# A change to a kernel

A Trainium2 kernel in raw Bass. Each change is traced through the code before it is run; then its result is given, and at the end why.

## The inputs

From the reference program:

~~~python
D_MODEL = 1024
BATCH = 1
SEQ = 256
DEPTH = 2
CHUNK = 64
N_BRANCH = 4
W_BRANCH = 512
LRU_HEADS = 8
LRU_BLOCK = W_BRANCH // LRU_HEADS
LRU_CONV = 4
LRU_C = 8.0
SWA_HEADS = 8
SWA_KV_HEADS = 2
SWA_HEAD_DIM = W_BRANCH // SWA_HEADS
SWA_WINDOW = 128
SWA_PREV_CHUNKS = SWA_WINDOW // CHUNK - 1
ROPE_THETA = 10000.0
MLSTM_HEADS = 4
MLSTM_HEAD_DIM = W_BRANCH // MLSTM_HEADS
CONV_WIDTH = 31
D_FF = 2816
FFN_RESIDUAL = 0.5
PLE_DIM = 256
N_NORMS = 4
LN_EPS = 1e-5
DEEPNORM_ALPHA = (2 * DEPTH) ** 0.25
DEEPNORM_BETA = (8 * DEPTH) ** -0.25
MASK_VALUE = -1e30
_COLS = (W_BRANCH, W_BRANCH,
         SWA_HEADS * SWA_HEAD_DIM, SWA_KV_HEADS * SWA_HEAD_DIM, SWA_KV_HEADS * SWA_HEAD_DIM,
         W_BRANCH, W_BRANCH, W_BRANCH, W_BRANCH, MLSTM_HEADS, MLSTM_HEADS,
         W_BRANCH, W_BRANCH,
         N_BRANCH * D_MODEL)
SPLIT_POINTS = tuple(int(c) for c in np.cumsum(_COLS)[:-1])
N_IN = int(sum(_COLS))
MLSTM_F_COL = SPLIT_POINTS[9]
~~~

The reference program's inputs, by name, type and shape:

~~~text
x: float32 [1, 256, 1024]
p: float32 [2, 1, 256, 256]
ln_g: float32 [2, 4, 1024]
ln_b: float32 [2, 4, 1024]
ffn_w_in: float32 [2, 2, 1024, 5632]
ffn_w_out: float32 [2, 2, 2816, 1024]
w_in: float32 [2, 1024, 8968]
b_in: float32 [2, 8968]
conv_w: float32 [2, 4, 512]
conv_b: float32 [2, 512]
w_rg: float32 [2, 2, 8, 64, 64]
b_rg: float32 [2, 2, 512]
lru_lambda: float32 [2, 512]
sinks: float32 [2, 8]
dw_w: float32 [2, 31, 512]
dw_b: float32 [2, 512]
cln_g: float32 [2, 512]
cln_b: float32 [2, 512]
w_br: float32 [2, 4, 512, 1024]
w_out: float32 [2, 1024, 1024]
ple_w: float32 [2, 256, 1024]
ple_gate_w: float32 [2, 1024, 1024]
ple_gate_b: float32 [2, 1024]
~~~

## The kernel

This version passes the check below. Parts that the changes do not touch are left out, as marked.

~~~python
from contextlib import ExitStack
import numpy as np
import concourse.bass as bass
from concourse import mybir
F32 = mybir.dt.float32
F32R = mybir.dt.float32r
ALU = mybir.AluOpType
ACT = mybir.ActivationFunctionType
AX_X = mybir.AxisListType.X
P = 128
DEPTH = 2
T = 256
TT = T // P
D = 1024
KD = D // P
DFF = 2816
NFF = DFF // 256
W = 512
KW = W // P
NB = 4
L = 64
NCH = T // L
PAD = L
TAPS = 31
LTAPS = 4
HEADS_C = 4
ALPHA = float((2 * DEPTH) ** 0.25)
EPS = 1e-5
MASKED = -1e30
RING = 4
RAWS = 3
HIDS = 3
SLOT = 2048
A_X, A_Y, B_Q, B_K, B_V = 0, 512, 1024, 1536, 1664
C_Q, C_K, C_V, C_O, C_I, C_F = 1792, 2304, 2816, 3328, 3840, 3844
D_A, D_G, GATES = 3848, 4360, 4872
N_IN = 8968
GROUPS = [C_V, D_G, D_A, A_X, A_Y, C_Q, C_K, C_O, B_Q, "kv"]
ORDER = [0, 2, 1, 3]
STEP_SLOT = (0, 1, 0, 1)
CONV_OPS = TAPS * KW
BY_TOKENS = [(0, 0), (0, 1), (1, 0), (1, 1)]
BY_COLUMNS = [(0, 0), (1, 0), (0, 1), (1, 1)]
FFN_CHUNKS = 3 * NFF
AT_FFN1 = 0
AT_IN = AT_FFN1 + FFN_CHUNKS
AT_STEP = AT_IN + 2 * len(GROUPS) - 1
AT_OUT = AT_STEP + 3 * 2 * NB
AT_FFN2 = AT_OUT + 4
AT_PW = AT_FFN2 + FFN_CHUNKS
AT_PG = AT_PW + 1
CHUNKS = AT_PG + 4
AT_BQ = (AT_IN + 16, AT_IN + 17)
PC_IN = 0
PC_Q2 = 70
PC_CW, PC_CB, PC_RG, PC_LAM = 74, 90, 94, 102
PC_DB, PC_CG, PC_CLB = 106, 110, 114
ROWS0 = 118
PC_DW = ROWS0
PC_G = PC_DW + TAPS * KW
PC_B = PC_G + 32
PCN = PC_B + 32
K_ID, K_TRI, K_ROT, K_COS, K_SIN, K_SEL, K_ONE = 0, 128, 256, 384, 640, 896, 1408
K_N = K_ONE + 256
def bias_col(off):
    return PC_IN + (off // P if off < C_I else 30 + (off - D_A) // P)
def gu_at(j):
    return 0 if j == 0 else 28 if j == NFF - 1 else 3 * j - 1
def wo_at(j):
    return 3 * j + 4 if j < NFF - 3 else 22 + j
def gate_chunk(s, kk):
    return AT_STEP + (3 * s if s < 7 else 20) + kk
def branch_chunk(s):
    return AT_STEP + (3 * s + 2 if s < 6 else 16 + s)
# ... lines 75 to 92 left out
def build(nc, x, p, ln_g, ln_b, ffn_w_in, ffn_w_out, w_in, b_in, conv_w, conv_b, w_rg, b_rg,
# ... lines 94 to 96 left out
    with ctx:
        def sb(name, shape, dt=F32):
            return ctx.enter_context(nc.sbuf_tensor(name, shape, dt))
        def sem(name):
            return ctx.enter_context(nc.semaphore(name))
# ... lines 102 to 104 left out
        xtok = sb("xtok", [P, TT, D])
# ... lines 106 to 119 left out
        S = sb("S", [P, 8, 1024])
# ... lines 121 to 150 left out
        def s4(i):
            return S[:, i, :].rearrange("p (m t) -> p m t", m=KW)
# ... lines 153 to 161 left out
        PT = S[:, 4:6, :].rearrange("p a (h j) -> p a h j", h=8)
# ... lines 163 to 168 left out
        ps = ctx.enter_context(nc.psum_tensor("ps", [P, 8, 512], F32))
        ident = kc[:, K_ID:K_ID + P]
        def heads_read(a, u):
            return a.rearrange("p (k u m d) -> p u k m d", u=2, m=4, d=64)[:, u]
        def heads_paired(a, u):
            return a.rearrange("p (k m u d) -> p u k m d", u=2, m=4, d=64)[:, u]
# ... lines 175 to 189 left out
        chunk_used = sem("chunk_used")
# ... lines 191 to 243 left out
        pg_done = sem("pg_done")
# ... lines 245 to 282 left out
        z_made = sem("z_made")
        zs_made = sem("zs_made")
# ... lines 285 to 288 left out
        def _(sp):
# ... lines 290 to 312 left out
            def tiles(w, k0, kn, c0, cn):
                return w.rearrange("(k p) n -> p k n", p=P)[:, k0:k0 + kn, c0:c0 + cn]
            def ffn(c0, l, f):
                win = ffn_w_in[l, f].rearrange("(k p) (u n) -> p k u n", p=P, u=2)
                wout = ffn_w_out[l, f].rearrange("(k p) n -> p k n", p=P)
                for j in range(NFF):
                    for kk in range(2):
                        chunk(c0 + gu_at(j) + kk, win[:, 4 * kk:4 * kk + 4, :, 256 * j:256 * j + 256], (4, 2, 256))
                        if c0 + gu_at(j) + kk == 0:
                            sp.dma_start(xtok[:, 1, :], x[0, P:T, :]).then_inc(x_in[1], 16)
                    if 1 <= j < NFF - 2:
                        chunk(c0 + wo_at(j - 1), wout[:, 2 * j - 2:2 * j, :], (2, 1024))
                for j in range(NFF - 3, NFF):
                    chunk(c0 + wo_at(j), wout[:, 2 * j:2 * j + 2, :], (2, 1024))
            sp.dma_start(kc[:, K_ID:K_ID + P], consts[:, K_ID:K_ID + P]).then_inc(ident_in, 16)
            sp.dma_start(xtok[:, 0, :], x[0, 0:P, :]).then_inc(x_in[0], 16)
            for l in range(DEPTH):
                base = l * CHUNKS
# ... lines 331 to 360 left out
                for cg in range(2):
                    for kk in range(2):
                        chunk(c, tiles(ple_gate_w[l], 4 * kk, 4, cg * W, W), (4, W))
                        c += 1
            sp.wait_ge(xtok_made, 16 * DEPTH - 2)
            sp.dma_start(out[0, 0:P, :], xtok[:, 0, :]).then_inc(out_done, 16)
            for h in range(2):
                sp.wait_ge(xtok_made, 16 * DEPTH - 1 + h)
                sp.dma_start(out[0, P:T, W * h:W * h + W], xtok[:, 1, W * h:W * h + W]).then_inc(out_done, 16)
            sp.wait_ge(out_done, 48)
        @block.gpsimd
        def _(pool):
            step = [0]
            def link(ins):
                step[0] += 1
                ins.then_inc(pool_step, 1)
                pool.wait_ge(pool_step, step[0])
            def load_gb(l, i):
                for dst, src in ((g_bc, ln_g), (b_bc, ln_b)):
                    pool.dma_start(dst[:, :], src[l, i:i + 1, :].to_broadcast([P, D])).then_inc(gb_in, 16)
            def load_layer(l):
                for par in range(2):
                    a = 64 * par
                    pool.dma_start(
                        wbd[a:a + 64, :, a:a + 64],
                        w_rg[l].rearrange("g (m q) i j -> q i (g m) j", q=2)[par]).then_inc(lay_in, 16)
                pool.dma_start(wif[:, :, :], w_in[l].rearrange("(k p) n -> p k n", p=P)[:, :, C_I:C_I + 8]).then_inc(lay_in, 16)
                pool.dma_start(bif[:, :], b_in[l:l + 1, C_I:C_I + 8].to_broadcast([P, 8])).then_inc(lay_in, 16)
                pool.dma_start(cvb[:, :], b_in[l:l + 1, C_V:C_V + W].to_broadcast([P, W])).then_inc(lay_in, 16)
                pool.dma_start(snk[:, :], sinks[l:l + 1, :].to_broadcast([P, 8])).then_inc(lay_in, 16)
# ... lines 391 to 396 left out
                def row(tile, a, n, src):
                    pool.dma_start(prow[a:a + n, tile, :], src.rearrange("(r c) -> r c", c=P)).then_inc(rows_in[l], 16)
# ... lines 399 to 439 left out
        def _(act):
            made = [0]
            step = [0]
            def link(ins):
                step[0] += 1
                ins.then_inc(act_step, 1)
                act.wait_ge(act_step, step[0])
            def hi(c, paired=False):
                slot, source = c % RING, c % RAWS
                act.wait_ge(raw_full[source], 32 * ((c + 1) // RAWS))
                if c >= RING:
                    act.wait_ge(chunk_used, c - RING + 1)
                if paired:
                    nc.scalar.copy(heads_paired(whi[:, slot, :], 0), heads_read(raw[:, source, :], 0))
                    nc.scalar.copy(heads_paired(whi[:, slot, :], 1), heads_read(raw[:, source, :], 1)).then_inc(whi_made, 1)
                else:
                    nc.scalar.copy(whi[:, slot, :], raw[:, source, :]).then_inc(whi_made, 1)
            def his(upto):
                while made[0] < min(upto, DEPTH * CHUNKS):
                    hi(made[0], paired=made[0] % CHUNKS in AT_BQ)
                    made[0] += 1
            def ffn(c0, n0, middle=None):
                for j in range(NFF):
# ... lines 463 to 472 left out
                    if j == 0:
                        act.wait_ge(chunk_used, g + 2)
                        nc.scalar.activation(sil[:, 1, :], ps[:, 1, 0:256], ACT.Silu).then_inc(silu_made, 1)
                    else:
# ... lines 477 to 488 left out
            def split_x(n, t):
                for g in range(2):
                    act.wait_ge(xhat_T, 4 * n + 2 * t + g + 1)
                    half_x = ps[:, 2 + 2 * t + g, :].rearrange("p (k t) -> p k t", k=4)
                    nc.scalar.copy(xhi[:, 4 * g:4 * g + 4, P * t:P * t + P], half_x).then_inc(xhi_made, 1)
            def evac(l, dst, func, col, bank, signal, tiles=KW):
                for m in range(tiles):
                    ins = nc.scalar.activation(dst[:, m, :], ps[:, bank + m // 2, 256 * (m % 2):256 * (m % 2) + 256],
                                               func, bias=pc[:, l, col + m:col + m + 1])
                ins.then_inc(signal, 1)
            def flat(bank, n):
                return ps[:, bank:bank + n, :].rearrange("p a b -> p (a b)")
            def head(i):
                act.wait_ge(head_in[i], 32)
                nc.scalar.copy(whi[:, i // 2, 1024 * (i % 2):1024 * (i % 2) + 1024],
                               raw[:, i // 2, 1024 * (i % 2):1024 * (i % 2) + 1024]).then_inc(whi_made if i % 2 else head_hi, 1)
# ... lines 505 to 509 left out
            for l in range(DEPTH):
# ... lines 511 to 518 left out
                if l == 0:
                    act.wait_ge(pc_made, DEPTH)
                if l == 0:
                    act.wait_ge(lam_abs, 1)
                    nc.scalar.activation(spt[:, 1, :], spt[:, 0, :], ACT.Exp, scale=-1.0).then_inc(lam_exp, 1)
                def group(g):
                    his(base + AT_IN + 2 * g + RING + 1)
                    act.wait_ge(chunk_used, base + AT_IN + 2 * g + 2)
                    his(base + AT_IN + 2 * g + RING + 2)
                group(0)
                act.wait_ge(if_raw, l + 1)
                nc.scalar.copy(ifr[:, :], ps[0:8, 6, 0:256]).then_inc(ifr_made, 1)
                group(1)
                evac(l, sg, ACT.Sigmoid, bias_col(D_G), 2, sgd_made)
                group(2)
                act.wait_ge(f_abs, l + 1)
# ... lines 535 to 543 left out
                act.wait_ge(rg_done, l + 1)
                evac(l, s4(3), ACT.Sigmoid, PC_RG, 4, gates_made)
                evac(l, s4(4), ACT.Sigmoid, PC_RG + 4, 6, gates_made)
                act.wait_ge(gates_made, 2 * l + 2)
                act.wait_ge(lam_made, 1)
# ... lines 549 to 563 left out
                group(7)
                evac(l, s4(3), ACT.Sigmoid, bias_col(C_O), 2, co_made)
                group(8)
                act.wait_ge(kq_done, l + 1)
                evac(l, qraw, ACT.Identity, PC_Q2, 0, bq_made)
                act.wait_ge(chunk_used, base + AT_STEP)
                his(base + AT_STEP + RING)
                nc.scalar.activation(qraw[:, KW, :], ps[:, 2, 0:256], ACT.Identity,
# ... lines 572 to 574 left out
                for s in range(8):
# ... lines 576 to 584 left out
                    if s == 6:
# ... lines 586 to 592 left out
                        ins.then_inc(bD_made, 1)
                        act.wait_ge(bD_made, l + 1)
                        nc.scalar.copy(bhi[:, 1, :, :], s4(1)).then_inc(bhi_made, 1)
                    act.wait_ge(chunk_used, base + gate_chunk(s, 1) + 1)
                    his(base + gate_chunk(s, 1) + RING + 1)
                    if s == 0:
                        act.wait_ge(hc_T, l + 1)
                    elif s < 7:
                        act.wait_ge(prod_made, 8 * l + s)
                    if s < 7:
                        evac(l, sg, ACT.Sigmoid, bias_col(GATES + n * D + (s % 2) * W), 0, sig_made)
                    else:
                        evac(l, s4(4), ACT.Sigmoid, bias_col(GATES + n * D + (s % 2) * W), 4, sig_made)
                    if s == 0:
                        act.wait_ge(bC_made, l + 1)
                        nc.scalar.copy(bhi[:, 1, :, :], s4(3)).then_inc(bhi_made, 1)
                    if s == 3:
                        act.wait_ge(p_T, l + 1)
                        for pr in range(2):
                            ins = nc.scalar.copy(S[:, 4 + pr, :], flat(4 + 2 * pr, 2))
                        ins.then_inc(pt_made, 1)
                    if s == 5:
                        act.wait_ge(d_made, l + 1)
                        nc.scalar.activation(s4(1), yc, ACT.Square).then_inc(dsq_made, 1)
                for h in range(2):
                    act.wait_ge(prod_made, 8 * l + 7 + h)
                    nc.scalar.copy(xhi[:, 4 * h:4 * h + 4, :], merged[:, 4 * h:4 * h + 4, :]).then_inc(mhi_made, 1)
                    his(base + AT_OUT + 3 + h)
                his(base + AT_FFN2 + 2)
                split_x(4 * l + 2, 0)
                his(base + AT_FFN2 + 4)
                split_x(4 * l + 2, 1)
                def embed():
                    act.wait_ge(pT_made, l + 1)
                    nc.scalar.copy(phi, S[:, 3, 512:1024].rearrange("p (k t) -> p k t", k=2)).then_inc(phi_made, 1)
                ffn(base + AT_FFN2, (2 * l + 1) * NFF, embed)
                his(base + AT_PW + 2)
                split_x(4 * l + 3, 0)
                his(base + CHUNKS)
                split_x(4 * l + 3, 1)
                for a, (t, c) in enumerate(BY_TOKENS):
                    if a == 2:
                        his(base + CHUNKS + 2)
                    if a == 3 and l + 1 < DEPTH:
                        split_x(4 * l + 4, 0)
                    act.wait_ge(z_made, 4 * l + a + 1)
                    z = S[:, 5 + t, W * c:W * c + W]
                    nc.scalar.activation(z, z, ACT.Sigmoid).then_inc(zs_made, 1)
                if l + 1 < DEPTH:
                    his(base + CHUNKS + 4)
                    split_x(4 * l + 4, 1)
        @block.vector
        def _(dve):
            made = [0]
            step = [0]
            def link(ins):
                step[0] += 1
                ins.then_inc(vec_step, 1)
                dve.wait_ge(vec_step, step[0])
            def lo(c, paired=False):
                slot, source = c % RING, c % RAWS
                dve.wait_ge(whi_made, c + 1)
                if paired:
                    for u in range(2):
                        ins = nc.vector.tensor_tensor(heads_paired(wlo[:, slot, :], u), heads_read(raw[:, source, :], u),
                                                      heads_paired(whi[:, slot, :], u).bitcast(F32), ALU.subtract)
                    ins.then_inc(wlo_made, 1)
                    return
                nc.vector.tensor_tensor(wlo[:, slot, :], raw[:, source, :], whi[:, slot, :].bitcast(F32),
                                        ALU.subtract).then_inc(wlo_made, 1)
            def los(upto):
                while made[0] < min(upto, DEPTH * CHUNKS):
                    lo(made[0], paired=made[0] % CHUNKS in AT_BQ)
                    made[0] += 1
            def ffn(c0, n0, middle=None):
                def product(n, q):
                    if n > 0:
                        dve.wait_ge(hlo_made, n)
                    dve.wait_ge(silu_made, 2 * n + q + 1)
                    nc.vector.scalar_tensor_tensor(hf[:, q, :], sil[:, q, :], 0.5, ps[:, q, 256:512],
                                                   ALU.mult, ALU.mult).then_inc(h_made, 1)
                def sums(n, q, g):
                    if q == 0:
                        dve.wait_ge(gate0_done, n + 1)
                    else:
                        dve.wait_ge(chunk_used, g + 2)
                    nc.vector.tensor_reduce(S[:, 0:2, 512 + 256 * q:768 + 256 * q],
                                            ps[:, 2 * q:2 * q + 2, :].rearrange("p u (h t) -> p u t h", h=2),
                                            AX_X, ALU.add).then_inc(gsum_made, 1)
                def product_of_sums(n, q):
                    dve.wait_ge(hlo_made, n)
                    dve.wait_ge(gsum_made, 2 * (n - n0 // NFF) - 1 + q)
                    dve.wait_ge(silu_made, 2 * n + q + 1)
                    nc.vector.scalar_tensor_tensor(hf[:, q, :], sil[:, q, :], 0.5, usum[:, q, :],
                                                   ALU.mult, ALU.mult).then_inc(h_made, 1)
                for j in range(NFF):
# ... lines 689 to 694 left out
                    else:
                        for q in range(2):
                            sums(n, q, g)
                            product_of_sums(n, q)
                    if j == 0 and middle is not None:
                        middle()
                    dve.wait_ge(hhi_made, n + 1)
# ... lines 702 to 705 left out
            def low_x(n, t):
                for g in range(2):
                    dve.wait_ge(xhi_made, 4 * n + 2 * t + g + 1)
                    cols = slice(P * t, P * t + P)
                    nc.vector.tensor_tensor(xlo[:, 4 * g:4 * g + 4, cols],
                                            ps[:, 2 + 2 * t + g, :].rearrange("p (k t) -> p k t", k=4),
                                            xhi[:, 4 * g:4 * g + 4, cols].bitcast(F32), ALU.subtract).then_inc(xlo_made, 1)
            def half_of(a, t, c):
                return a[:, t, W * c:W * c + W]
            def norm(l, i, quarters, following, middle=None):
                nn = 4 * l + i
                last = nn == 4 * DEPTH - 1
                if nn == 0:
                    for t in range(TT):
                        dve.wait_ge(x_in[t], 16)
                else:
                    dve.wait_ge(xtok_made, 4 * nn)
                def normalise(t):
                    dve.wait_ge(gb_in, 32 * (nn + 1))
                    dve.wait_ge(var_made, 2 * nn + t + 1)
                    for c in range(2):
                        ins = nc.vector.scalar_tensor_tensor(half_of(r, t, c), half_of(r, t, c), mv[:, t, 0:1],
                                                             g_bc[:, W * c:W * c + W], ALU.subtract, ALU.mult)
                        link(ins)
                    dve.wait_ge(rstd_made, 2 * nn + t + 1)
                    for c in range(2):
                        nc.vector.scalar_tensor_tensor(half_of(xtok, t, c), half_of(r, t, c), rstd[:, t:t + 1],
                                                       b_bc[:, W * c:W * c + W], ALU.mult,
                                                       ALU.add).then_inc(xtok_made, 1)
                for a, (t, c, make) in enumerate(quarters):
                    make()
                    ins = nc.vector.bn_stats(stats[:, t, c, :], half_of(r, t, c))
                    if c == 1:
                        link(ins)
                        nc.vector.bn_aggr(mv[:, t, :], stats[:, t, :, :].rearrange("p a b -> p (a b)")).then_inc(var_made, 1)
                        normalise(t)
                        if last or (i == 3 and t == 0):
                            continue
                        los(following + 2 + t + (i == 2 and t == 1))
                        low_x(nn + 1, t)
                los(following + 4)
            def residual(t, c, acc):
                link(nc.vector.scalar_tensor_tensor(half_of(r, t, c), half_of(xtok, t, c), ALPHA, acc,
                                                    ALU.mult, ALU.add))
            def ffn_quarters(n, last_chunk):
                def make(a, t, c):
                    if a < 3:
                        dve.wait_ge(down_done, 3 * n + a + 1)
                    else:
                        dve.wait_ge(chunk_used, last_chunk + 1)
                    residual(t, c, ps[:, 4 + 2 * t + c, :])
                return [(t, c, lambda a=a, t=t, c=c: make(a, t, c)) for a, (t, c) in enumerate(BY_TOKENS)]
            def log1p(t, s, e, q, pl, between=None):
                link(nc.vector.tensor_scalar(s, e, 2.0, None, ALU.add))
                link(nc.vector.reciprocal(q, s))
                link(nc.vector.tensor_tensor(s, e, q, ALU.mult))
                link(nc.vector.tensor_tensor(q, s, s, ALU.mult))
                link(nc.vector.tensor_scalar(pl, q, 1.0 / 15, None, ALU.mult))
                if between is not None:
                    between()
                for k in (13, 11, 9, 7, 5, 3):
                    link(nc.vector.scalar_tensor_tensor(pl, pl, 1.0 / k, q, ALU.add, ALU.mult))
                link(nc.vector.scalar_tensor_tensor(t, pl, 1.0, s, ALU.add, ALU.mult))
            conv_at = [0]
            def conv_taps(l, n):
                for _ in range(min(n, CONV_OPS - conv_at[0])):
# ... lines 772 to 774 left out
                    if k == 0:
                        ins = nc.vector.tensor_scalar(yc[:, m, :], src, w, pc[:, l, PC_DB + m:PC_DB + m + 1],
                                                      ALU.mult, ALU.add)
                    else:
                        dve.wait_ge(conv_step, CONV_OPS * l + conv_at[0] - KW + 1)
                        ins = nc.vector.scalar_tensor_tensor(yc[:, m, :], src, w, yc[:, m, :], ALU.mult, ALU.add)
                    ins.then_inc(conv_step, 1)
                    conv_at[0] += 1
            def branch_low(slot, src, count):
                dve.wait_ge(bhi_made, count)
                nc.vector.tensor_tensor(blo[:, slot, :, :], src, bhi[:, slot, :, :].bitcast(F32),
                                        ALU.subtract).then_inc(blo_made, 1)
            def merged_low(l, h):
                dve.wait_ge(mhi_made, 2 * l + h + 1)
                nc.vector.tensor_tensor(xlo[:, 4 * h:4 * h + 4, :], merged[:, 4 * h:4 * h + 4, :],
                                        xhi[:, 4 * h:4 * h + 4, :].bitcast(F32),
                                        ALU.subtract).then_inc(mlo_made, 1)
            def parameters():
                for l in range(DEPTH):
                    dve.wait_ge(prow_T, l + 1)
                    nc.vector.tensor_copy(pc[:, l, 0:ROWS0], ps[:, 2 + l, 0:ROWS0])
                    nc.vector.tensor_copy(pc[:, l, ROWS0:PC_G], ps[:, 2 + l, P:P + TAPS * KW])
                    nc.vector.tensor_copy(pc[:, l, PC_G:PCN], ps[:, 2 + l, 2 * P:2 * P + 64]).then_inc(pc_made, 1)
            def decay_arguments():
                dve.wait_ge(pc_made, DEPTH)
                for l in range(DEPTH):
                    lam = pc[:, l, PC_LAM:PC_LAM + 4]
                    link(nc.vector.tensor_scalar(spt[:, 0, 4 * l:4 * l + 4], lam, -1.0, None, ALU.mult))
                    link(nc.vector.tensor_scalar(spt[:, 5, 4 * l:4 * l + 4], spt[:, 0, 4 * l:4 * l + 4], 0.0, None, ALU.max))
                    ins = nc.vector.tensor_tensor(spt[:, 0, 4 * l:4 * l + 4], spt[:, 0, 4 * l:4 * l + 4], lam, ALU.max)
                    if l + 1 < DEPTH:
                        link(ins)
                    else:
                        ins.then_inc(lam_abs, 1)
            def recurrence_rates():
                dve.wait_ge(lam_exp, 1)
                log1p(spt[:, 4, :], spt[:, 2, :], spt[:, 1, :], spt[:, 3, :], spt[:, 4, :])
                link(nc.vector.tensor_scalar(spt[:, 4, :], spt[:, 4, :], 2.0, None, ALU.mult))
                link(nc.vector.tensor_tensor(spt[:, 4, :], spt[:, 4, :], spt[:, 5, :], ALU.add))
                nc.vector.tensor_scalar(lam4[:, :, :].rearrange("p l m -> p (l m)"), spt[:, 4, :], -8.0, None,
                                        ALU.mult).then_inc(lam_made, 1)
            def head_low(i):
                if i % 2 == 0:
                    dve.wait_ge(head_hi, i // 2 + 1)
                else:
                    dve.wait_ge(whi_made, i // 2 + 1)
                part = slice(1024 * (i % 2), 1024 * (i % 2) + 1024)
                nc.vector.tensor_tensor(wlo[:, i // 2, part], raw[:, i // 2, part], whi[:, i // 2, part].bitcast(F32),
                                        ALU.subtract).then_inc(wlo_made if i % 2 else head_lo, 1)
# ... lines 824 to 828 left out
            for l in range(DEPTH):
# ... lines 830 to 839 left out
                def group(g):
                    los(base + AT_IN + 2 * g + RING + 1)
                    dve.wait_ge(chunk_used, base + AT_IN + 2 * g + 2)
                group(0)
                for t in range(TT):
# ... lines 845 to 876 left out
                link(nc.vector.tensor_scalar(fcol, fcol, 0.0, None, ALU.min))
                nc.vector.scalar_tensor_tensor(fcol, f8[1], -2.0, fcol, ALU.mult, ALU.add).then_inc(ifc_made, 1)
                group(3)
                dve.wait_ge(if_T, l + 1)
                link(nc.vector.tensor_tensor_scan(cum, kc[0:4, K_ONE:K_ONE + T], ps[0:4, 7, 256:512], 0.0, ALU.mult, ALU.add))
                link(nc.vector.tensor_tensor(rows[:, 0, :], ps[0:4, 7, 0:256], cum, ALU.subtract))
                link(nc.vector.tensor_tensor_scan(rows[:, 1, :], rows[:, 0, :], rows[:, 0, :], 0.0, ALU.max, ALU.max))
                nc.vector.tensor_tensor(rows[:, 2, :], rows[:, 1, :], cum, ALU.add).then_inc(rows_made, 1)
                group(4)
                dve.wait_ge(ax_made, l + 1)
                for k in range(LTAPS):
                    for m in range(KW):
                        u = s4(1)[:, m, :]
                        w = pc[:, l, PC_CW + KW * k + m:PC_CW + KW * k + m + 1]
                        if k == 0:
                            ins = nc.vector.tensor_scalar(u, axp[:, m, 0:T], w, pc[:, l, PC_CB + m:PC_CB + m + 1],
                                                          ALU.mult, ALU.add)
                        else:
                            ins = nc.vector.scalar_tensor_tensor(u, axp[:, m, k:k + T], w, u, ALU.mult, ALU.add)
                    if k < LTAPS - 1:
                        link(ins)
# ... lines 898 to 904 left out
                link(nc.vector.tensor_tensor(S[:, 3, :], S[:, 5, :], S[:, 5, :], ALU.mult))
                nc.vector.scalar_tensor_tensor(S[:, 3, :], S[:, 3, :], 1.0, S[:, 0, :], ALU.add,
                                               ALU.mult).then_inc(om_made, 1)
                dve.wait_ge(rows_T, l + 1)
# ... lines 909 to 917 left out
                for m in range(KW):
                    ins = nc.vector.tensor_tensor_scan(s4(3)[:, m, :], s4(5)[:, m, :], s4(4)[:, m, :], 0.0,
                                                       ALU.mult, ALU.add)
                link(ins)
                nc.vector.tensor_tensor(S[:, 5, :], S[:, 3, :], S[:, 2, :], ALU.mult).then_inc(bA_made, 1)
# ... lines 923 to 955 left out
                for s in range(8):
                    if s == 1:
# ... lines 958 to 967 left out
                        for g in range(2):
                            a, b = (q[:, 2 * g:2 * g + 2, :].rearrange("p h (c q) -> p c h q", c=NCH) for q in (qraw, qrot))
                            nc.vector.tensor_tensor(qr[:, g], a, b, ALU.add)
                        nc.vector.tensor_tensor(kr[:, PAD:], qraw[:, KW, :], qrot[:, KW, :], ALU.add).then_inc(rope_made, 1)
                    if s == 4:
                        branch_low(0, ps[:, 4:6, :].rearrange("p a (b t) -> p (a b) t", b=2), NB * l + 3)
# ... lines 974 to 984 left out
                    if s == 1:
# ... lines 986 to 990 left out
                        for hp in range(2):
                            for u in range(2):
                                a = slice(64 * hp, 64 * hp + 64)
                                ins = nc.vector.tensor_scalar(
                                    sk[a, :].rearrange("p (r u c g) -> p u r c g", r=2, u=2, c=2)[:, u],
# ... lines 996 to 1004 left out
                    if s == 6:
                        dve.wait_ge(dvar_done, l + 1)
                        nc.vector.tensor_scalar(S[:, 1, 0:256], ps[:, 7, 0:256], EPS, None, ALU.add).then_inc(dvar_made, 1)
                        dve.wait_ge(dstd_made, l + 1)
                        dve.wait_ge(d_made, l + 1)
# ... lines 1010 to 1013 left out
                    if s == 2:
                        dve.wait_ge(p_exp, l + 1)
                        link(nc.vector.tensor_reduce(soft[:, 0, :], pf, AX_X, ALU.add))
                        link(nc.vector.tensor_tensor(soft[:, 0, :], soft[:, 0, :], soft[:, 3, :], ALU.add))
                        link(nc.vector.reciprocal(soft[:, 4, :], soft[:, 0, :]))
                        nc.vector.tensor_tensor(pf, pf, soft[:, 4, :].unsqueeze(2).to_broadcast([P, 16, P]),
                                                ALU.mult).then_inc(p_made, 1)
                    if s == 3:
                        conv_taps(l, 16)
                    if s == 4:
                        conv_taps(l, CONV_OPS)
                    if s == 6:
                        branch_low(1, s4(1), NB * l + 4)
                        continue
                    for e in (6, 7) if s == 7 else (s,):
                        dve.wait_ge(chunk_used, base + branch_chunk(e) + 1)
                        dve.wait_ge(sig_made, 8 * l + e + 1)
                        half_m = merged[:, 4 * (e % 2):4 * (e % 2) + 4, :].rearrange("p k t -> p (k t)")
                        br = ps[:, 0:2, :] if e == 7 else ps[:, 2:4, :]
                        br = br.rearrange("p a b -> p (a b)")
                        gate = S[:, 4, :] if e == 7 else S[:, 0, :]
                        if e < 2:
                            nc.vector.tensor_tensor(half_m, br, gate, ALU.mult).then_inc(prod_made, 1)
                        else:
                            dve.wait_ge(prod_made, 8 * l + e)
                            link(nc.vector.tensor_tensor(S[:, 3, :], br, gate, ALU.mult))
                            nc.vector.tensor_tensor(half_m, half_m, S[:, 3, :], ALU.add).then_inc(prod_made, 1)
                        if e == 6:
                            merged_low(l, 0)
                            los(base + AT_OUT + 3)
                merged_low(l, 1)
                los(base + AT_FFN2 + 1)
                def mixed(a, t, c):
                    if t == 0:
                        dve.wait_ge(mix_done, 2 * l + c + 1)
                    else:
                        dve.wait_ge(chunk_used, base + AT_FFN2 - 1 + c)
                    residual(t, c, ps[:, 4 + 2 * t + c, :])
                norm(l, 1, [(t, c, lambda a=a, t=t, c=c: mixed(a, t, c)) for a, (t, c) in enumerate(BY_TOKENS)],
                     base + AT_FFN2)
                def embed():
                    pT = S[:, 3, 512:1024]
                    dve.wait_ge(p_turned, l + 1)
                    nc.vector.tensor_copy(pT, ps[:, 6, :]).then_inc(pT_made, 1)
                    dve.wait_ge(phi_made, l + 1)
                    nc.vector.tensor_tensor(plo, pT.rearrange("p (k t) -> p k t", k=2), phi.bitcast(F32),
                                            ALU.subtract).then_inc(plo_made, 1)
                ffn(base + AT_FFN2, (2 * l + 1) * NFF, embed)
                norm(l, 2, ffn_quarters(2 * l + 1, base + AT_PW - 1), base + AT_PW)
                los(base + CHUNKS)
                dve.wait_ge(pb_in, 16 * (l + 1))
                def gate(a):
                    t, c = BY_TOKENS[a]
                    if t == 0:
                        dve.wait_ge(pg_done, 2 * l + c + 1)
                    else:
                        dve.wait_ge(chunk_used, base + AT_PG + 2 * c + 2)
                    nc.vector.tensor_tensor(S[:, 5 + t, W * c:W * c + W], ps[:, 2 + 2 * t + c, :],
                                            S[:, 4, W * c:W * c + W], ALU.add).then_inc(z_made, 1)
                def embedded(a, t, c):
                    if a == 2:
                        los(base + CHUNKS + 1)
                    gate(a)
                    if l + 1 < DEPTH and a == 2:
                        los(base + CHUNKS + 2)
                    if l + 1 < DEPTH and a == 3:
                        low_x(4 * l + 4, 0)
                    e = S[:, 5 + t, W * c:W * c + W]
                    dve.wait_ge(zs_made, 4 * l + a + 1)
                    link(nc.vector.tensor_tensor(e, e, ps[:, 6 * t + c, :], ALU.mult))
                    residual(t, c, e)
                norm(l, 3, [(t, c, lambda a=a, t=t, c=c: embedded(a, t, c)) for a, (t, c) in enumerate(BY_TOKENS)],
                     base + CHUNKS)
        @block.tensor
        def _(pe):
            xh, xl = xhi, xlo
            def mm3(dst, a_hi, a_lo, b_hi, b_lo, start, stop):
                nc.tensor.matmul(dst, a_hi, b_hi, start=start, stop=False, skip_group_check=True)
                nc.tensor.matmul(dst, a_hi, b_lo, start=False, stop=False, skip_group_check=True)
                return nc.tensor.matmul(dst, a_lo, b_hi, start=False, stop=stop, skip_group_check=True)
            def weights(c, k, n):
                slot = c % RING
                return [w[:, slot, 0:k * n].rearrange("p (k n) -> p k n", k=k) for w in (whi, wlo)]
            def chunk_ready(c, j=0):
                pe.wait_ge(wlo_made, c + 1 + RING * j)
            def fresh_tokens(c0, t, bank, n, halves, signal=None):
                x = slice(P * t, P * t + P)
                for kk in range(2):
                    w, v = weights(c0 + kk, 4, W)
                    if not halves:
                        chunk_ready(c0 + kk)
                    pe.wait_ge(xhi_made, 4 * n + 2 * t + kk + 1)
                    for k in range(4):
                        if halves and k == 0:
                            pe.wait_ge(head_lo, kk + 1)
                        if halves and k == 2:
                            chunk_ready(c0 + kk)
                        hi = xh[:, 4 * kk + k, x]
                        nc.tensor.matmul(ps[:, bank, :], hi, w[:, k, :], start=kk == 0 and k == 0, stop=False,
                                         skip_group_check=True)
                        nc.tensor.matmul(ps[:, bank, :], hi, v[:, k, :], start=False, stop=False, skip_group_check=True)
                    pe.wait_ge(xlo_made, 4 * n + 2 * t + kk + 1)
                    for k in range(4):
                        ins = nc.tensor.matmul(ps[:, bank, :], xl[:, 4 * kk + k, x], w[:, k, :], start=False,
                                               stop=kk == 1 and k == 3, skip_group_check=True)
                    if t == 1:
                        ins.then_inc(chunk_used, 1)
                if signal is not None:
                    ins.then_inc(signal, 1)
            def cm_chunk(c, kk, bank, bh, bl, first=True, last=True):
                chunk_ready(c)
                w, v = weights(c, 4, W)
                for m in range(KW):
                    for k in range(4):
                        ins = mm3(ps[:, bank + m // 2, 256 * (m % 2):256 * (m % 2) + 256],
                                  w[:, k, P * m:P * m + P], v[:, k, P * m:P * m + P], bh[:, 4 * kk + k, :], bl[:, 4 * kk + k, :],
                                  start=first and k == 0 and m % 2 == 0, stop=last and k == 3)
                ins.then_inc(chunk_used, 1)
            def tokens(c, kk, bank, cg, t, signal=None, last=False):
                chunk_ready(c)
                w, v = weights(c, 4, W)
                for k in range(4):
                    ins = mm3(ps[:, bank + 2 * t + cg, :], xh[:, 4 * kk + k, P * t:P * t + P],
                              xl[:, 4 * kk + k, P * t:P * t + P], w[:, k, :], v[:, k, :],
                              start=kk == 0 and k == 0, stop=kk == 1 and k == 3)
                if last:
                    ins.then_inc(chunk_used, 1)
                elif signal is not None:
                    ins.then_inc(signal, 1)
            def turn_x(n, t, src):
                for k in range(KD):
                    if n > 0 and k % 4 == 0:
                        pe.wait_ge(xtok_made, 4 * (n - 1) + 2 * t + 1 + k // 4)
                    ins = nc.tensor.transpose(ps[:, 2 + 2 * t + k // 4, P * (k % 4):P * (k % 4) + P],
                                              src[:, t, P * k:P * k + P], ident)
                    if k % 4 == 3:
                        ins.then_inc(xhat_T, 1)
            def ffn(c0, n0, version, middle=None, late=None):
                def turn_hidden():
                    pe.wait_ge(h_made, 2 * n0 + 2)
                    for q in range(2):
                        for t in range(TT):
                            ins = nc.tensor.transpose(ps[:, 7, 256 * q + P * t:256 * q + P * t + P],
                                                      hf[:, t, P * q:P * q + P], ident)
                    ins.then_inc(h0_T, 1)
                def gate_up(j):
                    n, c = n0 + j, c0 + gu_at(j)
                    for kk in range(2):
                        chunk_ready(c + kk)
                        w, v = [a[:, (c + kk) % RING, :].rearrange("p (k u n) -> p k u n", k=4, u=2) for a in (whi, wlo)]
                        for q in (1, 0) if j == 1 and kk == 0 else (0, 1):
                            if kk == 0 and j > 1:
                                pe.wait_ge(gsum_made, 2 * (n - n0 // NFF) - 3 + q)
                            elif kk == 0 and q == 0:
                                pe.wait_ge(h_made, 2 * n)
                            for u in range(2):
                                for k in range(4):
                                    nc.tensor.matmul(ps[:, 2 * q + u, :], w[:, k, u, P * q:P * q + P], xhl[:, :, 4 * kk + k, :],
                                                     start=kk == 0 and k == 0, stop=False, skip_group_check=True)
                                    ins = nc.tensor.matmul(ps[:, 2 * q + u, 256:512], v[:, k, u, P * q:P * q + P],
                                                           xh[:, 4 * kk + k, :], start=False, stop=kk == 1 and k == 3,
                                                           skip_group_check=True)
                            if kk == 1 and q == 0:
                                ins.then_inc(gate0_done, 1)
                        ins.then_inc(chunk_used, 1)
                        if j == 1 and kk == 0:
                            turn_hidden()
                def down(j, t):
                    c = c0 + wo_at(j)
                    pe.wait_ge(hlo_made, n0 + j + 1)
                    chunk_ready(c)
                    w, v = weights(c, 2, D)
                    hi, lo = hhi[j % HIDS], hlo[j % HIDS]
                    for cg in range(2):
                        for k in range(2):
                            ins = mm3(ps[:, 4 + 2 * t + cg, :], hi[:, k, P * t:P * t + P], lo[:, k, P * t:P * t + P],
                                      w[:, k, W * cg:W * cg + W], v[:, k, W * cg:W * cg + W],
                                      start=j == 0 and k == 0, stop=j == NFF - 1 and k == 1)
                        if t == 1 and cg == 1:
                            ins.then_inc(chunk_used, 1)
                        elif j == NFF - 1:
                            ins.then_inc(down_done, 1)
# ... lines 1196 to 1198 left out
                if n0 == 0:
                    pe.wait_ge(x_in[1], 16)
                turn_x(version, 1, xtok)
                fresh_tokens(c0, 1, 1, version, n0 == 0)
                if middle is not None:
# ... lines 1204 to 1215 left out
                for j in range(NFF - 3, NFF):
                    down(j, 0)
                    if j == NFF - 3 and late is not None:
                        pe.wait_ge(h_made, 2 * (n0 + NFF))
                        late()
                for j in range(NFF - 3, NFF - 1):
                    down(j, 1)
                if late is not None:
                    pe.wait_ge(pc_made, DEPTH)
                turn_x(version + 1, 0, xtok)
                down(NFF - 1, 1)
            def parameters():
                for l in range(DEPTH):
                    prow = S[:, 2 + 3 * l:5 + 3 * l, 0:P]
                    pe.wait_ge(rows_in[l], 224)
                    nc.tensor.transpose(ps[:, 2 + l, 0:ROWS0], prow[0:ROWS0, 0, :], ident[0:ROWS0, 0:ROWS0])
                    nc.tensor.transpose(ps[:, 2 + l, P:P + TAPS * KW], prow[0:TAPS * KW, 1, :],
                                        ident[0:TAPS * KW, 0:TAPS * KW])
                    nc.tensor.transpose(ps[:, 2 + l, 2 * P:2 * P + 64], prow[0:64, 2, :],
                                        ident[0:64, 0:64]).then_inc(prow_T, 1)
            def keep_busy(count):
                for _ in range(count):
                    nc.tensor.matmul(ps[:, 7, 0:P], ones_d[:, :], ones_d[:, :], start=True, stop=True, skip_group_check=True)
# ... lines 1239 to 1241 left out
            pe.wait_ge(x_in[0], 16)
            turn_x(0, 0, xtok)
            keep_busy(14)
            for l in range(DEPTH):
# ... lines 1246 to 1250 left out
                def group(g):
# ... lines 1252 to 1255 left out
                    if off == "kv":
                        c = base + AT_IN + 2 * g
                        chunk_ready(c)
                        w, v = weights(c, KD, 2 * P)
                        for m in range(2):
                            for k in range(KD):
                                ins = mm3(ps[:, bank, 256 * m:256 * m + 256], w[:, k, P * m:P * m + P],
                                          v[:, k, P * m:P * m + P], xh[:, k, :], xl[:, k, :],
                                          start=m == 0 and k == 0, stop=k == KD - 1)
                        ins.then_inc(chunk_used, 1)
                        return
                    for kk in range(2):
                        cm_chunk(base + AT_IN + 2 * g + kk, kk, bank, xh, xl, first=kk == 0, last=kk == 1)
                def mm(dst, a, b, start=True, stop=True):
                    return nc.tensor.matmul(dst, a, b, start=start, stop=stop, skip_group_check=True)
                pe.wait_ge(h_made, 2 * (2 * l + 1) * NFF)
                fresh_tokens(base + AT_IN, 0, 0, nn + 1, False)
                turn_x(nn + 1, 1, xtok)
                fresh_tokens(base + AT_IN, 1, 1, nn + 1, False)
                pe.wait_ge(wif_made, l + 1)
                for k in range(KD):
                    ins = mm3(ps[0:8, 6, 0:256], wif_hi[:, k, :], wif_lo[:, k, :], xh[:, k, :], xl[:, k, :],
                              start=k == 0, stop=k == KD - 1)
                ins.then_inc(if_raw, 1)
# ... lines 1280 to 1330 left out
                def product(s, bank):
                    pe.wait_ge(blo_made, NB * l + s // 2 + 1)
                    slot = STEP_SLOT[s // 2]
                    cm_chunk(base + branch_chunk(s), 0, bank, bhi[:, slot, :, :], blo[:, slot, :, :])
                for s in range(8):
# ... lines 1336 to 1339 left out
                    for kk in range(2):
                        cm_chunk(base + gate_chunk(s, kk), kk, 4 if s == 7 else 0, xh, xl, first=kk == 0, last=kk == 1)
                    if s == 0:
                        pe.wait_ge(hc_made, l + 1)
# ... lines 1344 to 1372 left out
                    if s == 6:
                        continue
                    if s == 0:
                        pe.wait_ge(bk_made, l + 1)
# ... lines 1377 to 1406 left out
                def out(kk, cg, t):
                    tokens(base + AT_OUT + 2 * kk + cg, kk, 4, cg, t, mix_done if kk == 1 and t == 0 else None, last=t == 1)
                pe.wait_ge(mlo_made, 2 * l + 1)
                out(0, 0, 0)
                out(0, 1, 0)
                out(0, 0, 1)
                pe.wait_ge(mlo_made, 2 * l + 2)
                out(1, 0, 0)
                out(1, 1, 0)
                out(0, 1, 1)
                out(1, 0, 1)
                turn_x(nn + 2, 0, xtok)
                out(1, 1, 1)
                def embedding_input():
                    pe.wait_ge(p_in, 16 * (l + 1))
                    for k in range(2):
                        for t in range(TT):
                            ins = nc.tensor.transpose(ps[:, 6, 256 * k + P * t:256 * k + P * t + P],
                                                      S[:, 3, 256 * t + P * k:256 * t + P * k + P], ident)
                    ins.then_inc(p_turned, 1)
                ffn(base + AT_FFN2, (2 * l + 1) * NFF, nn + 2, middle=embedding_input)
                def embedding(t):
                    w, v = weights(base + AT_PW, 2, D)
                    for cg in range(2):
                        for k in range(2):
                            ins = mm3(ps[:, 6 * t + cg, :], phi[:, k, P * t:P * t + P], plo[:, k, P * t:P * t + P],
                                      w[:, k, W * cg:W * cg + W], v[:, k, W * cg:W * cg + W], start=k == 0, stop=k == 1)
                    return ins
                chunk_ready(base + AT_PW)
                pe.wait_ge(plo_made, l + 1)
                pe.wait_ge(h_made, 2 * (2 * l + 2) * NFF)
                embedding(0)
                pe.wait_ge(var_made, 2 * (nn + 3))
                embedding(1).then_inc(chunk_used, 1)
                def gate(cg, kk, t):
                    if cg == 0:
                        pe.wait_ge(xlo_made, 4 * (nn + 3) + 2 * t + kk + 1)
                    tokens(base + AT_PG + 2 * cg + kk, kk, 2, cg, t, pg_done if kk == 1 and t == 0 else None, last=t == 1)
                gate(0, 0, 0)
                turn_x(nn + 3, 1, xtok)
                gate(0, 1, 0)
                gate(1, 0, 0)
                gate(1, 1, 0)
                gate(0, 0, 1)
                gate(0, 1, 1)
                gate(1, 0, 1)
                if l + 1 < DEPTH:
                    turn_x(nn + 4, 0, xtok)
                gate(1, 1, 1)
_INS = ["x", "p", "ln_g", "ln_b", "ffn_w_in", "ffn_w_out", "w_in", "b_in", "conv_w", "conv_b", "w_rg",
        "b_rg", "lru_lambda", "sinks", "dw_w", "dw_b", "cln_g", "cln_b", "w_br", "w_out", "ple_w",
        "ple_gate_w", "ple_gate_b"]
def kernel(**inputs):
    import concourse.bacc as bacc
    from concourse.bass_utils import run_bass_kernel_spmd
    nc = bacc.Bacc("TRN2", target_bir_lowering=False, num_devices=1)
    arrays = {f"in_{n}": np.ascontiguousarray(inputs[n]) for n in _INS}
    arrays["in_consts"] = constants()
    args = [nc.dram_tensor(n, a.shape, mybir.dt.from_np(a.dtype), kind="ExternalInput").ap()
            for n, a in arrays.items()]
    out = nc.dram_tensor("out_x", (1, T, D), F32, kind="ExternalOutput").ap()
    build(nc, *args, out)
    got = run_bass_kernel_spmd(nc, [arrays], core_ids=[0])
    return got.results[0]["out_x"]
~~~

## The check

Each version is built for the chip and then run in the instruction-level simulator with its race detector on. The run must end, and the outputs must be finite and agree with the reference within bounds. A version can fail by a data race, a semaphore race, a deadlock, NaN or inf, wrong values, a read of memory that it has not written, or a refusal by the build. The simulator fills memory that was never written with NaN and refuses most reads of bytes that still belong to an earlier tile. The race detector takes semaphore waits and drains, with what follows from them, as order. Queue order serves between TensorE's matmuls and transposes, except in the row-tile case below; on another engine it does not order a compute instruction's write after an earlier compute instruction's read, whatever the distance. It also counts as data races, when nothing orders them, two engines on one PSUM bank and 32-partition quadrant, reads included; two matmuls from different row tiles of one tiling mode into one bank and quadrant; and two Pool instructions in which different Q7 cores both read or both write the same 16 partitions, the cores being counted from each operand's start partition. A wait on an engine's compute instruction covers its earlier compute instructions. Most reads of SBUF or PSUM bytes last written under another tensor's name are refused, padding included.

## Change 1, to the kernel above

~~~diff
--- before.py
+++ after.py
@@ -635,6 +635,12 @@
                         his(base + CHUNKS + 2)
                     if a == 3 and l + 1 < DEPTH:
                         split_x(4 * l + 4, 0)
+                    if a == 3 and l + 1 == DEPTH:
+                        for h in range(2):
+                            act.wait_ge(z_made, 4 * l + 4 + h)
+                            z = S[:, 6, W + 256 * h:W + 256 * h + 256]
+                            nc.scalar.activation(z, z, ACT.Sigmoid).then_inc(zs_made, 1)
+                        continue
                     act.wait_ge(z_made, 4 * l + a + 1)
                     z = S[:, 5 + t, W * c:W * c + W]
                     nc.scalar.activation(z, z, ACT.Sigmoid).then_inc(zs_made, 1)
@@ -1062,6 +1068,18 @@
                 norm(l, 2, ffn_quarters(2 * l + 1, base + AT_PW - 1), base + AT_PW)
                 los(base + CHUNKS)
                 dve.wait_ge(pb_in, 16 * (l + 1))
+                def last_tile():
+                    for h in range(2):
+                        cols = slice(W + 256 * h, W + 256 * h + 256)
+                        if h == 0:
+                            dve.wait_ge(pg_done, 2 * l + 3)
+                        else:
+                            dve.wait_ge(chunk_used, base + AT_PG + 4)
+                        e = S[:, 6, cols]
+                        nc.vector.tensor_tensor(e, ps[:, 5, 256 * h:256 * h + 256], S[:, 4, cols], ALU.add).then_inc(z_made, 1)
+                        dve.wait_ge(zs_made, 4 * l + 4 + h)
+                        link(nc.vector.tensor_tensor(e, e, ps[:, 7, 256 * h:256 * h + 256], ALU.mult))
+                        link(nc.vector.scalar_tensor_tensor(r[:, 1, cols], xtok[:, 1, cols], ALPHA, e, ALU.mult, ALU.add))
                 def gate(a):
                     t, c = BY_TOKENS[a]
                     if t == 0:
@@ -1073,6 +1091,9 @@
                 def embedded(a, t, c):
                     if a == 2:
                         los(base + CHUNKS + 1)
+                    if a == 3 and l + 1 == DEPTH:
+                        last_tile()
+                        return
                     gate(a)
                     if l + 1 < DEPTH and a == 2:
                         los(base + CHUNKS + 2)
@@ -1449,10 +1470,24 @@
                 gate(1, 1, 0)
                 gate(0, 0, 1)
                 gate(0, 1, 1)
-                gate(1, 0, 1)
                 if l + 1 < DEPTH:
+                    gate(1, 0, 1)
                     turn_x(nn + 4, 0, xtok)
-                gate(1, 1, 1)
+                    gate(1, 1, 1)
+                    continue
+                for h in range(2):
+                    for kk in range(2):
+                        c = base + AT_PG + 2 + kk
+                        chunk_ready(c)
+                        w, v = [a[:, :, 256 * h:256 * h + 256] for a in weights(c, 4, W)]
+                        for k in range(4):
+                            x_k = 4 * kk + k
+                            ins = mm3(ps[:, 5, 256 * h:256 * h + 256], xh[:, x_k, P:T], xl[:, x_k, P:T], w[:, k, :], v[:, k, :],
+                                      start=h == 0 and kk == 0 and k == 0, stop=kk == 1 and k == 3)
+                        if h == 1:
+                            ins.then_inc(chunk_used, 1)
+                    if h == 0:
+                        ins.then_inc(pg_done, 1)
 _INS = ["x", "p", "ln_g", "ln_b", "ffn_w_in", "ffn_w_out", "w_in", "b_in", "conv_w", "conv_b", "w_rg",
         "b_rg", "lru_lambda", "sinks", "dw_w", "dw_b", "cln_g", "cln_b", "w_br", "w_out", "ple_w",
         "ple_gate_w", "ple_gate_b"]
~~~

### Trace

1. The hunks, in order.
- Hunk 1 (ScalarE): for `l + 1 == DEPTH` and `a == 3`, the single sigmoid on `S[:, 6, 512:1024]` becomes two sigmoids of 256 columns. They wait on `z_made` at `4*l+4+h`, and each increments `zs_made`.
- Hunk 2 (VectorE): new `last_tile()`. It reads `ps[:, 5, 256h:256h+256]`, `ps[:, 7, ...]`, `S[:, 4, cols]` and `xtok[:, 1, cols]`, and writes `S[:, 6, cols]` and `r[:, 1, cols]`. It waits on `pg_done`, `chunk_used` and `zs_made`, and increments `z_made`.
- Hunk 3 (VectorE): `embedded` calls `last_tile()` and returns for `a == 3` in the last layer.
- Hunk 4 (TensorE): in the last layer `gate(1, 0, 1)` and `gate(1, 1, 1)` are replaced by a loop over `h`, `kk`, `k` that writes `ps[:, 5, 256h:256h+256]`. It increments `pg_done` after `h == 0`, and `chunk_used` twice in `h == 1`. For `l = 0` the order of calls is as before.

2. Numbers. Only `l = 1` is changed. `NFF = 11`, `FFN_CHUNKS = 33`, `AT_IN = 33`, `AT_STEP = 52`, `AT_OUT = 76`, `AT_FFN2 = 80`, `AT_PW = 113`, `AT_PG = 114`, `CHUNKS = 118`. With `base = l * CHUNKS`, `base = 118`. The new loop uses chunks `c = 234, 235`, slots `234 % 4 = 2` and `235 % 4 = 3`. These are the last chunks, so no later `hi` overwrites the slots while the loop reads them twice.

3. Do the semaphore counts agree?
- `pg_done`: each layer increments it in `gate(0, 1, 0)` and `gate(1, 1, 0)`, so it stands at 4 before the new loop. The `h == 0` end makes 5, and `last_tile` waits for `2*l+3 = 5`.
- Double attachment: in `h == 0` the line `if h == 1: ins.then_inc(chunk_used, 1)` is not taken, so the last matmul carries `pg_done` alone.
- `chunk_used`: after `gate(0, 1, 1)` it is `base + AT_PG + 2 = 234`, matching the wait in `gate(2)`. The `h == 1` trips give 235 and 236, and `last_tile` waits for `base + AT_PG + 4 = 236`.
- `z_made`: 7 after `gate(2)`, then 8 and 9. ScalarE waits for `4*1+4+h` = 8, 9.
- `zs_made`: 7, then 8 and 9, and VectorE waits for 8, 9.

Each semaphore has a single producing engine in the printed lines, and every wait can be met. No deadlock or semaphore race follows.

4. Removed waits. `gate(cg, kk, t)` waits on `xlo_made` only `if cg == 0`, so the two removed calls carried none. Their `chunk_ready(c)` is repeated in the loop. `gate(0, 0, 1)` and `gate(0, 1, 1)`, still ahead of the loop, wait for `xlo_made` at `4*(nn+3)+3` and `+4`. That covers both halves of `xh`, `xl` for tokens `P:T`, and the `low_x` read of bank 5 that precedes the new writes. On VectorE, the removed `residual` is replaced by a linked `scalar_tensor_tensor`, so the following `bn_stats` on `half_of(r, 1, 1)` is ordered.

5. Accumulation flags. Trip `h=0, kk=0, k=0` has `start=True`, which clears the written-bits of all of bank 5 and overwrites columns 0:256. The other 23 matmuls of `h = 0` add. Trip `h=1, kk=0, k=0` has `start=False`. Could it add onto the transposed data that `turn_x(nn + 3, 1, xtok)` left in bank 5? The Trainium skill, "PSUM — Partial Sum Buffer", states that the start flag clears the bits over the whole 2 KiB bank, and that a matmul without it overwrites where the bit is clear. Columns 256:512 are not written between the clear and this trip, so the first matmul overwrites and the rest add. The values are right.

6. Shapes and columns. `weights(c, 4, W)` gives `[128, 4, 512]`, sliced to 256 columns. The stationary operand `xh[:, x_k, P:T]` is 128 by 128, and the output is 128 by 256 fp32. The weight columns for `cg = 1` are 512:1024, so half `h` maps to `cols = 512+256h`, matching `S[:, 4, cols]`. Bank `6*t + c = 7` for `(1, 1)` matches `ps[:, 7, ...]`. Each VectorE instruction has at most one PSUM input. Nothing printed is illegal here; the declarations of `whi`, `xhi` and `r` are left out.

7. Bank 7 and `S[:, 6]`. `embedding(1)` writes banks 6 and 7 and increments `chunk_used` to 232, which the `gate(2)` wait for 234 covers. The new loop writes only bank 5, and ScalarE in this part touches only `S`. The chain on `e` runs VectorE write, `z_made`, sigmoid, `zs_made`, VectorE multiply, `link`, read. Earlier uses of `S[:, 6, 512:1024]` lie behind the same linked VectorE history as before. These accesses are ordered.

8. Bank 5: is the VectorE read of the first half ordered against the TensorE writes of the second half?
- TensorE: `if h == 0: ins.then_inc(pg_done, 1)` fires at 5. The next instructions are `chunk_ready(234)`, a wait on `wlo_made >= 235`, and then 24 matmuls into `ps[:, 5, 256:512]` on 128 partitions, with `chunk_ready(235)` between them.
- Both `wlo_made` waits were already met in `h = 0`. The increments come from `los(base + CHUNKS)`, far earlier on VectorE than `last_tile`. `los(base + CHUNKS + 1)` is capped at `DEPTH * CHUNKS = 236` and issues nothing.
- VectorE: `dve.wait_ge(pg_done, 2 * l + 3)`, then `tensor_tensor(e, ps[:, 5, 0:256], S[:, 4, cols], ALU.add)`, a read of bank 5 in all four quadrants.
- Read before the writes? That would need a TensorE wait on `z_made >= 8`, on a later VectorE signal or on a signal that follows from one of these, and the `h = 1` trips hold none.
- Writes before the read? That would need `chunk_used >= 236`, which VectorE waits for only at `h == 1`, after this read.

The columns are disjoint, 0:256 against 256:512. The check counts two engines on one PSUM bank and quadrant as a race, reads included. The Trainium skill, "PSUM — Partial Sum Buffer", also states that a different address in the same bank and quadrant still collides. The passing code signals `pg_done` per whole bank (banks 2 and 3) while TensorE moves on to other banks. The new code signals in the middle of one bank. The pair is unordered on every schedule.

9. Weighing. Counts, flags, shapes and the SBUF chains close in steps 3 to 7. One fault stands: the `h == 0` read of `ps[:, 5, 0:256]` on VectorE against the `h == 1` matmuls into `ps[:, 5, 256:512]`, with no wait or drain in either direction. It rests on printed lines only and does not depend on timing. The build is expected to succeed, and the run is expected to be stopped in the last layer by a PSUM bank race on bank 5.

Verdict before the run: it fails with a data race (chance of passing: 3 in 100).

### Result

The version failed with a data race.

~~~text
PsumBankConflict: PSUM bank conflict (core 0): DVE READ(ps) and the earlier PE WRITE(ps) both use PSUM bank 5, partitions 0-31, and nothing orders them: the earlier instruction is PE instruction #8754 and engine DVE is only synchronized with PE instructions through #8730.
Prior Instruction I-14221 :  PE Matmult out=[dt.float32@ps_set+2816:[[4096, 128], [1, 256]]] in=[dt.float32r@whi_set+7936:[[8192, 128], [1, 256]], dt.float32r@xhl_set+3968:[[4096, 128], [1, 128]]] start_tensor_calc=False stop_tensor_calc=True tile_size=(128, 128) tile_position=(0, 0)  update:S[chunk_used]++1
Current Instruction I-4746 : DVE TensorTensor wait:S[pg_done]>=5 out=[dt.float32@S_set+6656:[[8192, 128], [1, 256]]] in=[dt.float32@ps_set+2560:[[4096, 128], [1, 256]], dt.float32@S_set+4608:[[8192, 128], [1, 256]]] op=AluOpType.add  update:S[z_made]++1
~~~

## Trying a fix

Step 8 already found this fault. The DVE read at `ps_set+2560` is the `h == 0` half, waiting on `pg_done` at 5; the PE write at `ps_set+2816`, instruction #8754, ends the `h == 1` half in the same bank 5, while DVE is synchronized only through #8730. The halves need separate banks.

~~~diff
--- before.py
+++ after.py
@@ -1077,5 +1077,5 @@
                             dve.wait_ge(chunk_used, base + AT_PG + 4)
                         e = S[:, 6, cols]
-                        nc.vector.tensor_tensor(e, ps[:, 5, 256 * h:256 * h + 256], S[:, 4, cols], ALU.add).then_inc(z_made, 1)
+                        nc.vector.tensor_tensor(e, ps[:, 5 - 3 * h, 256 * h:256 * h + 256], S[:, 4, cols], ALU.add).then_inc(z_made, 1)
                         dve.wait_ge(zs_made, 4 * l + 4 + h)
                         link(nc.vector.tensor_tensor(e, e, ps[:, 7, 256 * h:256 * h + 256], ALU.mult))
@@ -1477,4 +1477,6 @@
                     continue
                 for h in range(2):
+                    if h == 1:
+                        pe.wait_ge(z_made, 4 * l + 1)
                     for kk in range(2):
                         c = base + AT_PG + 2 + kk
@@ -1483,6 +1485,6 @@
                         for k in range(4):
                             x_k = 4 * kk + k
-                            ins = mm3(ps[:, 5, 256 * h:256 * h + 256], xh[:, x_k, P:T], xl[:, x_k, P:T], w[:, k, :], v[:, k, :],
-                                      start=h == 0 and kk == 0 and k == 0, stop=kk == 1 and k == 3)
+                            ins = mm3(ps[:, 5 - 3 * h, 256 * h:256 * h + 256], xh[:, x_k, P:T], xl[:, x_k, P:T], w[:, k, :], v[:, k, :],
+                                      start=kk == 0 and k == 0, stop=kk == 1 and k == 3)
                         if h == 1:
                             ins.then_inc(chunk_used, 1)
~~~

The second half now goes to bank 2, whose last reader is `gate(0)` on VectorE. TensorE waits for that read through `z_made >= 5`, which depends only on the earlier `pg_done` count of 3, so no cycle forms. The later `z_made` increments follow the counted one. Each half starts its own bank, and `chunk_used >= 236` covers the bank 2 read. The risk left is a second fault behind the stopped run; the chains in the trace speak against one. Chance of passing: 92 in 100.

The patched version passed the check.

The pass confirms that the two halves may overlap across banks 5 and 2; the patched version was not run on a chip. It cures the fault and keeps the early start. It gives up the shared bank and adds a `z_made` wait on TensorE. "The halves need separate banks" is too strong: it holds only if the read and the second half's matmuls are to stay unordered. A TensorE wait for `z_made >= 8` before `h == 1` would order them in bank 5 as well. "Depends only" is false: `dve.wait_ge(pb_in, 16 * (l + 1))` and `los(base + CHUNKS)` also precede `gate(0)`, but neither needs the new matmuls.

## Why change 1 failed

The deciding rule is the check's: two engines on one bank and quadrant need an order, whatever the columns. The Trainium skill, "PSUM — Partial Sum Buffer", states the same for the chip. In the passing kernel the read of bank 5 waited for `chunk_used` from the bank's last matmul.

By that page, a chip raises `PSUM_COLLISION` when the accesses overlap in time, and the reader mostly gets wrong data (not run).

The trace in hindsight. Step 8 decided it. One detail there is false: "The increments come from `los(base + CHUNKS)`". By the printed calls that call, `los(236)`, issues only chunk 235. Chunk 234, which brings `wlo_made` to 235, comes at the latest from the `los` inside `norm(l, 2, ...)` at `t == 1`: 231 + 2 + 1 + 1 = 235. Both precede `last_tile`, so the finding holds.

Step 2 took `base` from the `sp` block; the message's `whi` offset 7936 = 3·2048 + 3·512 + 256 (slot 3) fits it, and `pg_done >= 5` fits `l = 1`. Step 6 lacked the declarations, and the build accepted the operands. Step 7 rested on left-out lines for earlier uses of `S[:, 6]`. Step 5's single start flag stays unconfirmed: the patched version starts each half.

To carry over. When a matmul group is split by columns so that VectorE can start on the first part early, check which PSUM bank the remaining matmuls write: disjoint columns of one bank and quadrant still conflict unless a wait orders the read and those matmuls. If a part moves to another bank, check that its matmuls are ordered after that bank's last reader, and that it has its own start flag.
